# A change to a kernel

A Trainium2 kernel in raw Bass. Each change is traced through the code before it is run; then its result is given, and at the end why.

## The inputs

From the reference program:

~~~python
D_MODEL = 1024
BATCH = 1
SEQ = 256
DEPTH = 2
FOURIER_WIDTH = D_MODEL // 2
FOURIER_GROUPS = 4
CONV_WIDTH = D_MODEL // 2
CONV_KERNEL = 31
HEAD_DIM = 64
N_Q_HEADS = D_MODEL // HEAD_DIM
N_KV_HEADS = N_Q_HEADS // 4
WINDOW = 128
BLOCK = 128
ROPE_THETA = 10000.0
N_EXPERTS = 16
EXPERT_FF = D_MODEL
CAPACITY_FACTOR = 2
EPS = 1e-6
N_EVEN = (DEPTH + 1) // 2
N_ODD = DEPTH // 2
F32 = jnp.float32
D_FF = 2816
Q_BLOCK = 128
N_BRANCH = 3
SB_HEADS = 8
SB_HD = 64
MLA_HEADS = 8
MLA_NOPE = 64
MLA_ROPE = 32
MLA_V = 64
MLA_Q_LORA = 256
MLA_KV_LORA = 128
NSA_HEADS = 8
NSA_GROUPS = 2
NSA_REP = NSA_HEADS // NSA_GROUPS
NSA_HD = 64
CMP_LEN = 32
CMP_STRIDE = 16
CMP_HIDDEN = 128
SLC_LEN = 64
SLC_TOPK = 16
SLC_Q_CHUNK = 64
WIN = 512
FORCE_SCORE = 1e3
NEG_INF = -1e30
SB_W = SB_HEADS * SB_HD
NSA_KV_W = NSA_GROUPS * NSA_HD
N_IN = sum(IN_SIZES)
_drawn_inputs = setup_inputs
def setup_inputs(seed=0):
    out = dict(first_inputs(seed))
    for name, value in second_inputs(seed + 1).items():
        if name != "x":
            out[name + "_2"] = value
    return out
def setup_inputs(seed=0):
    import zlib
    import numpy as np
    out = dict(_drawn_inputs(seed))
    spreads = {}
    factors = {'mix_norm_g': 7.908,
     'ffn_norm_g': 4.654,
     'conv_b': 5.565,
     'conv_ln_g': 8.0,
     'conv_ln_b': 8.0,
     'attn_sink': 8.0,
     'router_b': 8.0,
     'mla_q_norm_2': 8.0,
     'mla_kv_norm_2': 5.108,
     'mla_qk_gain_q_2': 8.0,
     'mla_qk_gain_k_2': 8.0,
     'nsa_q_gain_2': 8.0,
     'nsa_k_gain_2': 8.0}
    for name, (base, spread) in spreads.items():
        noise = np.random.default_rng([zlib.crc32(name.encode()), seed]).standard_normal(out[name].shape)
        drawn = base * np.exp(spread * noise) if base else spread * noise
        out[name] = __import__('jax').numpy.asarray(drawn.astype(out[name].dtype))
    for name, factor in factors.items():
        out[name] = (out[name] * factor).astype(out[name].dtype)
    return out
~~~

## The kernel

This version passes the check below. Parts that the changes do not touch are left out, as marked.

~~~python
import itertools
import math
import numpy as np
import concourse.bass as bass
from concourse import mybir
from concourse.alu_op_type import AluOpType as ALU
F32 = mybir.dt.float32
I32 = mybir.dt.int32
F32R = mybir.dt.float32r
ACT = mybir.ActivationFunctionType
AX = mybir.AxisListType
P = 128
S = 256
TT = S // P
D = 1024
KT = D // P
# ... lines 17 to 27 left out
HD = 64
CMP_N = (S - 32) // 16 + 1
C_SBQ, C_SBK, C_SBV, C_CQ, C_CKV, C_KR = 0, 512, 1024, 1536, 1792, 1920
C_NQ, C_CK, C_CV, C_SK, C_SV, C_WK, C_WV, C_GATE, C_MERGE = 1952, 2464, 2592, 2720, 2848, 2976, 3104, 3232, 3256
SLOT = 2048
# ... lines 33 to 40 left out
class Event:
    def __init__(self, nc, name, keys):
        self.name, self.sem, self.n = name, nc.alloc_semaphore("s_" + name), 0
        self.place = {key if type(key) is tuple else (key,): i + 1 for i, key in enumerate(keys)}
    def at(self, *key):
        key = key[0] if len(key) == 1 and type(key[0]) is tuple else key
        return self.sem, self.place[key]
    def inc(self, *key):
        key = key[0] if len(key) == 1 and type(key[0]) is tuple else key
        self.n += 1
        assert self.place[key] == self.n, (self.name, key, self.place[key], self.n)
        return self.sem, 1
class Line:
    def __init__(self, nc, name):
        self.sem, self.n, self.now = nc.alloc_semaphore("s_own_" + name), 0, None
    def own(self):
        self.n += 1
        self.now = (self.sem, self.n)
        return self.sem, 1
    def ev(self, event, *key):
        step = event.inc(*key)
        self.now = event.at(*key)
        return step
def keys(*dims):
    return list(itertools.product(*[range(d) if type(d) is int else d for d in dims]))
def run(steps):
    for _ in steps:
        pass
# ... lines 69 to 85 left out
def constants():
# ... lines 87 to 121 left out
        ok[:, g, g, :] = valid
# ... lines 123 to 128 stand in the diff
        ("mla_q_norm_2", 4), ("mla_kv_norm_2", 2), ("cmp_pos_k_2", 64), ("cmp_pos_v_2", 64)]
# ... lines 130 to 132 left out
    out, at = {}, 0
# ... lines 134 to 160 left out
    return np.ascontiguousarray(np.concatenate([np.asarray(x[n]).reshape(1, k) for n, k in ROWS], 1))
# ... lines 162 to 180 left out
    return np.ascontiguousarray(np.concatenate([t[name] for name, _ in SPECTRUM], 1), dtype=np.float32)
def build(nc, A, consts, n_col, n_row):
    T, V, C, G, Y = nc.tensor, nc.vector, nc.scalar, nc.gpsimd, nc.sync
# ... lines 184 to 191 left out
    hT = sb("hT", KT, S)
    gates_at = -(-nc.sbuf_base // 32) * 32
# ... lines 194 to 198 left out
    stat = sb("stat", 64)
    off, at = {}, 0
# ... lines 201 to 212 left out
    psum = nc.alloc_psum_tensor("psum", [P, 8, 512], F32)
    arena_r = nc.alloc_sbuf_tensor_at("arena_r", [P, ARENA], F32R, offset=arena_at)
# ... lines 215 to 220 stand in the diff
        return const_sb[:, a:a + n]
# ... lines 222 to 232 left out
    class Room:
        def __init__(self, plain, rounded, size, at=0):
            self.plain, self.rounded, self.size, self.top = plain, rounded, size, at
        def take(self, *shape, rounded=False):
            a, n = self.top, int(np.prod(shape))
            self.top += n
            assert self.top <= self.size, self.top
            return shaped((self.rounded if rounded else self.plain)[:, a:a + n], shape)
    def arena_from(at):
        return Room(arena, arena_r, ARENA, at)
# ... lines 243 to 284 left out
    at_.qT, at_.kT, at_.oT = r.take(8, S), r.take(4, S), r.take(8, S)
# ... lines 286 to 313 left out
    ff.hT = r.take(KT, 2 * S, rounded=True)
# ... lines 315 to 319 left out
    mx = Space()
    a = arena_from(0)
    cut_bufs[("mi", 0)] = cut_bufs[("mi", 1)] = [(a.take(SLOT, rounded=True), a.take(SLOT, rounded=True)) for _ in range(2)]
    mx.hT_high, mx.hT_low = a.take(KT, S, rounded=True), a.take(KT, S, rounded=True)
    a, r = arena_from(0), lent_from(0)
    mx.oT = a.take(3, 4, S)
    mark_o = a.top
    mx.nq, mx.kv = a.take(TT, 512), a.take(TT, 512)
    mx.mla_sums, mx.nsa_sums = a.take(TT, 8), a.take(TT, 8)
    mx.vm = a.take(TT, 8, HD)
    mark_mla = a.top
    mx.mqT, mx.mkT = a.take(8, S), a.take(8, S)
    mark_prep = a.top
    mx.merge, mx.low = r.take(3, TT, D), r.take(TT, 416)
    mx.ckT, mx.cvT = r.take(S), r.take(S)
    mx.gates = r.take(TT, 24)
    mark_sb = r.top
    mx.sqT, mx.skT, mx.sv = r.take(4, S), r.take(4, S), r.take(TT, 512)
    mx.z, mx.sp = r.take(2, 3 * P), r.take(2, 3 * P)
    mx.cT, mx.qm, mx.km = a.take(3, S), a.take(TT, 768), a.take(TT, 8, 96)
    mx.mt1, mx.mt2 = a.take(TT, 8, 16), a.take(TT, 8, 16)
    mx.kv5 = mx.kv.rearrange("p t (a b c) -> p t a b c", a=2, b=2)
# ... lines 342 to 353 stand in the diff
    mx.E, mx.pT = a.take(8, 32), a.take(8, P)
    a, r = arena_from(mark_o), lent_from(3 * TT * D)
    mx.y, mx.prod = a.take(TT, D), a.take(2, 512)
    a = arena_from(mark_mla)
    cut_bufs[("mo", 0)] = cut_bufs[("mo", 1)] = [(a.take(SLOT, rounded=True), a.take(SLOT, rounded=True)) for _ in range(2)]
    mx.oT_high, mx.oT_low = r.take(3, 4, S, rounded=True), r.take(3, 4, S, rounded=True)
    r = lent_from(3 * TT * D)
    mx.yT_high, mx.yT_low = r.take(KT, S, rounded=True), r.take(KT, S, rounded=True)
    class E:
        pass
    E.inputs, E.cols_in = nc.alloc_semaphore("s_inputs"), nc.alloc_semaphore("s_cols_in")
    E.ident_in, E.x_in = nc.alloc_semaphore("s_ident_in"), nc.alloc_semaphore("s_x_in")
    E.cond_a = Event(nc, "cond_silu", keys(1))
    E.cond_v = Event(nc, "cond", ["zero", 0])
    E.mod_half = Event(nc, "mod_products", keys(4, 6, 2))
    E.mod_part = Event(nc, "mod_parts", keys(4, 6))
    E.mod_cols = Event(nc, "mod_columns", [(m, c) for m in range(4) for c in range(2 if m == 2 else 1)])
    E.mod_biased = Event(nc, "mod_biased", [(m, c) for m in range(4) for c in range(2 if m == 2 else 1)])
    E.mod_gate = Event(nc, "mod_gate", [(m, n) for m in (0, 1, 3) for n in range(2)])
    E.gate_out = Event(nc, "gate_rows", [(m, n) for m in (0, 1, 2, 3) for n in range(2)])
    E.spread_v, E.spread_p = Event(nc, "spread_wide", keys(1)), Event(nc, "spread_products", keys(1))
    split_shift, split_gain, routed = (0, 2), (5, 6, 7, 8, 9, 10), (1, 3)
    E.x_new = Event(nc, "x_new", keys(11, (0, "half", 1)))
    E.norm_act = Event(nc, "norm_act", keys(11, ("sqrt0", "x0", "sqrt1", "x1")))
    E.norm_r0 = Event(nc, "norm_r0", keys(11))
    E.norm_dve = Event(nc, "norm_dve", keys(11, ("tail", "r1", "x1")))
    E.hT_pe = Event(nc, "hT_turned", [(u, k) for u in range(11) if u != 4 for k in range(KT)])
    E.hT_act = Event(nc, "hT_act", [(u, k) for u in range(4) for k in range(KT) if k % 2])
    E.hT_high = Event(nc, "hT_high", [(u, k) for u in range(11) if u in split_shift + split_gain for k in range(KT)])
    E.hT_dve = Event(nc, "hT_dve", [(u, k) for u in range(11) if u != 4 for k in range(KT) if u not in routed or k % 2 == 0])
    E.gained = Event(nc, "gained", keys(4))
    E.hT_whole = Event(nc, "hT_whole", [(u, k) for u in (6, 9) for k in (0, 4, 5, 6, 1, 2, 3, 7)])
    E.hT_sum = Event(nc, "hT_sum", [(u, k) for u in split_shift for k in range(0, KT, 2)])
# ... lines 387 to 389 left out
    E.cut_high, E.cut_low = Event(nc, "cut_high", pieces), Event(nc, "cut_low", pieces)
    final = {(st, c, n - 1) for st, c, n in stages if st != "mi"} | {("mo", c, p) for c in range(2) for p in (1, 3, 5)}
    products = {"fc": 6, "at": 6, "ff": FT, "mi": 9, "mo": 0}
    E.cut_used = Event(nc, "cut_multiplied", [(st, c, p) for st, c, n in stages for p in range(products[st], n)
                                              if (st, c, p) not in final])
    E.rows = Event(nc, "rows_product", [(st, c, p, b) for st, c, n in stages for p in range(n) if (st, c, p) in final
                                        for b in range(4)])
    E.fc_pe = Event(nc, "fc_pe", ["gate0", "gate1", "value0", "value1", "taps", ("f", 0), ("f", 1), "ahead", ("f", 2), ("f", 3), *[("back", j) for j in range(4)],
                                    "mean"] + [("ch", g) for g in range(4)] + ["var"] + [("seq", g) for g in range(4)])
    E.fc_act = Event(nc, "fc_act", [("sig", n) for n in range(TT)] + ["w", "wx"] + [("uf", n) for n in range(4)] +
                     [("conv", n) for n in range(4)] + [("mid", g) for g in range(4)] + [("std", 0)] + [("yf", g) for g in range(4)] +
                     [(s, n) for n in range(4) for s in ("silu", "yc")])
    E.fc_dve = Event(nc, "fc_dve", [("glu", n) for n in range(TT)] + ["gw"] +
# ... lines 403 to 409 stand in the diff
    E.at_turn = Event(nc, "at_turned", keys(12))
    E.at_even, E.at_odd = Event(nc, "at_even", keys(6)), Event(nc, "at_odd", keys(6))
    E.at_o_high, E.at_o_low = Event(nc, "at_o_high", keys(4)), Event(nc, "at_o_low", keys(4))
    E.rt_pe = Event(nc, "router_pe", keys(2, ["logits", "turn", "aff", "slots"] + [("first", n) for n in range(4)] + ["ret"] +
                                          [("gather", k) for k in range(KT)]))
    E.rt_dve = Event(nc, "router_dve", keys(2, [("xn_low", 0), ("xn_low", 1), "logits", "max", "aff", "slots", "slot_tok", "sel0",
                                                "sel"] + [("first", n) for n in (0, 2)] + ["gated", "ret"] +
                                            [("xg", k) for k in (0, 2, 4, 6)]))
    E.rt_act = Event(nc, "router_act", keys(2, [("xn_high", 0), ("xn_high", 1), "exp"] + [("first", n) for n in (1, 3)] +
                                            [("xg", k) for k in (1, 3, 5, 7)]))
# ... lines 420 to 438 left out
    E.probs = Event(nc, "probs", keys(n_unit))
# ... lines 440 to 446 stand in the diff
    E.filled = Event(nc, "filled", keys(2, 8, TT))
# ... lines 448 to 453 left out
    E.ml_pe = Event(nc, "mla_pe", keys(2, [("c", k) for k in range(3)] + [("q", n) for n in range(4)] +
                                       [("kv", n) for n in range(4)] + [("qT", h) for h in range(8)] + [("kT", h) for h in range(8)]))
    E.ml_act = Event(nc, "mla_act", keys(2, ["sqrt"] + [("v", n) for n in range(4)] + ["q_sqrt"] +
                                         [("qT", h) for h in range(1, 8, 2)] + ["k_sqrt"] + [("kT", h) for h in range(1, 8, 2)]))
# ... lines 458 to 466 stand in the diff
    E.cs_pe = Event(nc, "cmp_scores", keys(2, TT, ("s", "turn", "o")))
# ... lines 468 to 476 left out
    got = {}
# ... lines 478 to 499 left out
    def quad_piece(w, kp):
        rows = w[kp // 2 * 512:(kp // 2 + 1) * 512, :].rearrange("(p k) n -> p (k n)", p=P)
        return lambda s: s[:, 0:2 * D], rows[:, kp % 2 * 2 * D:(kp % 2 + 1) * 2 * D]
    def cols_chunk(w, c0, n, nk=KT, at=0):
        return (lambda s: s[:, at:at + nk * n].rearrange("p (k n) -> p k n", k=nk),
                w[:, c0:c0 + n].rearrange("(k p) n -> p k n", p=P))
    def half_chunk(w, h, c0, n):
        return (lambda s: s[:, 0:4 * n].rearrange("p (k n) -> p k n", k=4),
                w[h * 512:(h + 1) * 512, c0:c0 + n].rearrange("(k p) n -> p k n", p=P))
    at_chunks = [2, 0, 1]
# ... lines 510 to 516 stand in the diff
            n = turn[0]
            turn[0] = (n + 1) % turn[1]
            if owner[n] is not None:
                Y.wait_ge(*owner[n])
            for view, src in pieces:
                Y.dma_start(view(ring_sb[:, n, :]), src).then_inc(slot_sem[n], 16)
                landed[n] += 16
            owner[n] = freed
            got[name] = (ring_sb[:, n, :], slot_sem[n], landed[n])
# ... lines 526 to 530 left out
        def piece(st, c, p, *pieces):
            load((st, c, p), E.cut_low.at(st, c, p, 1), *pieces)
# ... lines 533 to 550 left out
        def swiglu(call, wi, wo):
            for f in range(FT):
                piece("ff", call, f, cols_chunk(wi, f * P, P), cols_chunk(wi, D_FF + f * P, P, at=KT * P))
            for k0 in range(0, FT, 2):
                piece("ff", call, FT + k0 // 2, rows_piece(wo, k0, 2))
        def fill_loads(layer, i):
# ... lines 557 to 587 stand in the diff
                    piece("mo", layer, 2 * i + h, rows_piece(A[name][layer], 2 * h, 2))
            for i in range(4):
                piece("mo", layer, 6 + i, rows_piece(A["w_out_2"][layer], 2 * i, 2))
        Y.dma_start(col_sb[:, :], A["cols"]).then_inc(E.cols_in, 16)
        Y.dma_start(const_sb[:, 0:2 * P], A["consts"][:, 0:2 * P]).then_inc(E.ident_in, 16)
        modulation(0, 0, 4)
        Y.dma_start(x[:, :, :], A["x"].rearrange("a (t p) d -> p (a t) d", p=P)).then_inc(E.x_in, 16)
# ... lines 595 to 639 left out
    def tensor_program():
        def mm(out, lhsT, rhs, start, stop, **kw):
            return T.matmul(out, lhsT, rhs, start=start, stop=stop, **kw)
        def tp(out, in_):
            k = in_.shape[0]
            return T.transpose(out, in_, ident[0:k, 0:k])
# ... lines 646 to 651 left out
        def stay_busy(n, bank):
            for _ in range(n):
                mm(psum[:, bank, :], busy_r[:, 0:P], busy_r[:, :], True, True)
# ... lines 655 to 1123 left out
        def mla_prepare(l):
# ... lines 1125 to 1154 left out
            for v, dst, ready in ((mx.qm, "qT", "q"), (mx.km.rearrange("p t h d -> p t (h d)"), "kT", "k")):
# ... lines 1156 to 1163 left out
                for h in range(8):
# ... lines 1165 to 1167 left out
                    i.then_inc(*E.ml_pe.inc(l, (dst, h)))
                    left[turn] = E.ml_act.at(l, (dst, h)) if h % 2 else E.ml_dve.at(l, (dst, h))
                    turn += 1
# ... lines 1171 to 1199 stand in the diff
                    yield
# ... lines 1201 to 1203 left out
            T.wait_ge(*E.ns_dve.at(l, "roped"))
            for k in range(KT):
                if k >= 3:
                    T.wait_ge(*(E.ns_act.at(l, ("T", k - 3)) if (k - 3) % 2 else E.ns_dve.at(l, ("T", k - 3))))
                for t in range(TT):
# ... lines 1209 to 1218 stand in the diff
                for h in range(8):
# ... lines 1220 to 1239 left out
        def mixer(l):
            u = norm_of_mix[l]
            high, low = mx.hT_high, mx.hT_low
            to_hT(u)
            for n in range(10):
# ... lines 1245 to 1249 left out
                if n >= 4:
                    T.wait_ge(*(E.mi_act.at(l, ("f", n - 4)) if n % 2 else E.mi_dve.at(l, ("f", n - 4))))
                elif n:
                    T.wait_ge(*E.hT_whole.at(u, 3 + n))
                for k in range(KT):
                    if n == 0:
                        T.wait_ge(*E.hT_dve.at(u, k))
                        if k == 4:
                            T.wait_ge(*E.cut_low.at("mi", l, 0, 1))
# ... lines 1259 to 1265 stand in the diff
                    for k in range(4):
                        for t in range(TT):
                            tok = slice(t * P, (t + 1) * P)
# ... lines 1269 to 1282 stand in the diff
            def fillers():
                for n in range(8):
                    slots = [got["fill", l, n, s] for s in range(2)]
                    for t in range(TT):
                        if n + t:
                            T.wait_ge(*(E.filled.at(l, n, 0) if t else E.filled.at(l, n - 1, 1)))
                        for s, (slot, *landed) in enumerate(slots):
                            if t == 0:
                                T.wait_ge(*landed)
# ... lines 1292 to 1297 left out
                                    yield
# ... lines 1299 to 1305 stand in the diff
                yield from compressed(l)
# ... lines 1307 to 1311 left out
            T.wait_ge(*E.ml_act.at(l, ("kT", 7)))
            T.wait_ge(*E.ml_dve.at(l, ("kT", 6)))
# ... lines 1314 to 1373 left out
    def scalar_program():
        def af(out, a, f, **kw):
            return C.activation(out, a, f, **kw)
        def cut(st, c, p, half=None, freed=None):
            slot, *landed = got[st, c, p]
            part = slice(0, SLOT) if half is None else slice(half * SLOT // 2, (half + 1) * SLOT // 2)
# ... lines 1380 to 1574 left out
        def attention(units, base, score_banks=((0, 1), (2, 3)), turn_banks=(4, 5), out_bank=6, bufs=None, late=None, after=None):
# ... lines 1576 to 1584 left out
            def back(u, n):
# ... lines 1586 to 1588 left out
                for kt in range(u["keys"]):
                    C.wait_ge(*E.turned.at(base + n, kt))
                    src = psum[:, turn_banks[kt % len(turn_banks)], :].rearrange("p (j c) -> p j c", j=4)
# ... lines 1592 to 1606 left out
        def windowed():
            high, low = mix_parts
# ... lines 1609 to 1616 left out
            def turned(i, b):
                k = at_turns[i]
                C.wait_ge(*E.at_turn.at(i))
                dst = at_.qT[:, k, :] if k < 8 else at_.kT[:, k - 8, :]
# ... lines 1621 to 1663 left out
        def stick_breaking(l):
            for n in range(4):
# ... lines 1666 to 1674 left out
                if n < 3:
                    C.preload_act_table(ACT.Softplus)
                yield
# ... lines 1678 to 1683 stand in the diff
                turn = 4 + n
                C.wait_ge(*E.ml_dve.at(l, ("k", n)))
                src = psum[:, 4 + turn % 3, :].rearrange("p (h d) -> p h d", d=P)
                af(mx.vm[:, n // 2, 4 * (n % 2):4 * (n % 2) + 4, :], src[:, :, HD:P], ACT.Copy).then_inc(*act.ev(E.ml_act, l, ("v", n)))
            yield
            turn = 8
            for name, dst, key in (("q", mx.mqT, "qT"), ("k", mx.mkT, "kT")):
                yield
                C.wait_ge(*E.ml_dve.at(l, name + "_var"))
                af(mx.mla_sums, mx.mla_sums, ACT.Sqrt).then_inc(*act.ev(E.ml_act, l, name + "_sqrt"))
# ... lines 1694 to 1696 left out
                for h in range(8):
                    if h % 2:
                        C.wait_ge(*E.ml_pe.at(l, (key, h)))
                        af(dst[0:96, h, :], psum[0:96, 4 + turn % 3, 0:S], ACT.Copy).then_inc(*act.ev(E.ml_act, l, (key, h)))
                    turn += 1
# ... lines 1702 to 1716 stand in the diff
                C.wait_ge(*E.ns_dve.at(l, ("var", n)))
                sums = mx.nsa_sums[:, :, 0:heads]
                af(sums, sums, ACT.Sqrt).then_inc(*act.ev(E.ns_act, l, ("sqrt", n)))
# ... lines 1720 to 1724 left out
            for k in range(1, KT, 2):
                C.wait_ge(*E.ns_pe.at(l, k))
                dst = mx.qT[:, k, :] if k < 4 else mx.kT[:, k - 4, :]
# ... lines 1728 to 1736 left out
        def mixer(l):
# ... lines 1738 to 1741 left out
            for n in range(10):
# ... lines 1743 to 1745 left out
                    continue
# ... lines 1747 to 1761 stand in the diff
                    for t in range(TT):
# ... lines 1763 to 1766 left out
                        dst = (mx.nq, mx.kv)[n][:, t, :] if n < 2 else mx.merge[:, (n - 2) // 2, t, n % 2 * 512:(n % 2 + 1) * 512]
                        af(dst, psum[:, 7, :], ACT.Copy).then_inc(*act.ev(E.filled, l, n, t))
# ... lines 1769 to 1775 stand in the diff
                yield from compressed(l)
# ... lines 1777 to 1781 left out
            def o_high(br):
                af(mx.oT_high[:, br], mx.oT[:, br], ACT.Copy).then_inc(*act.ev(E.o_high, l, br))
# ... lines 1784 to 1826 left out
    def vector_program():
# ... lines 1828 to 1835 left out
        def cp(out, a):
            return V.tensor_copy(out, a)
# ... lines 1838 to 1842 left out
        def cut(st, c, p, half=None):
            slot = got[st, c, p][0]
            high, low = parts(st, c, p)
            part = slice(0, SLOT) if half is None else slice(half * SLOT // 2, (half + 1) * SLOT // 2)
# ... lines 1847 to 2159 left out
        def windowed():
# ... lines 2161 to 2218 left out
            def o_low(hg):
                part = slice(2 * hg, 2 * hg + 2)
# ... lines 2221 to 2228 left out
        def swiglu(call, norm, layer):
# ... lines 2230 to 2240 left out
            for f in range(FT):
# ... lines 2242 to 2244 left out
                src = psum[:, 4 + 2 * (f % 2):6 + 2 * (f % 2), :].rearrange("p b (a s) -> p b s a", a=2)
# ... lines 2246 to 2273 left out
        def stick_breaking(l):
            for n in range(4):
# ... lines 2276 to 2285 left out
                cp(mx.oT[:, 0, n, :], psum[:, 2, 0:S]).then_inc(*dve.ev(E.sb_o, l, n))
        def mla_prepare(l):
# ... lines 2288 to 2290 left out
            V.wait_ge(*E.mi_act.at(l, ("t", 1)))
            V.wait_ge(*dve.now)
            for j, (a, n_) in enumerate(two):
                alone(tt(tmp[:, :, 0:n_], mx.low[:, :, a:a + n_], mx.low[:, :, a:a + n_], ALU.mult))
# ... lines 2295 to 2300 stand in the diff
                i = tt(mx.low[:, :, a:a + n_], mx.low[:, :, a:a + n_], deep(sums[:, :, j], n_), ALU.mult)
            i.then_inc(*dve.ev(E.ml_dve, l, "low"))
            yield
            for k in range(3):
                V.wait_ge(*E.ml_pe.at(l, ("c", k)))
                g = col("mla_q_norm_2", l * 2 + k, 1) if k < 2 else col("mla_kv_norm_2", l, 1)
                ts(mx.cT[:, k, :], psum[:, 4 + k, 0:S], g).then_inc(*dve.ev(E.ml_dve, l, ("c", k)))
            for n in range(4):
                V.wait_ge(*E.ml_pe.at(l, ("q", n)))
                cp(mx.qm[:, n // 2, n % 2 * 384:(n % 2 + 1) * 384], psum[:, 4 + n % 3, 0:384]).then_inc(*dve.ev(E.ml_dve, l, ("q", n)))
            yield
            for n in range(4):
                V.wait_ge(*E.ml_pe.at(l, ("kv", n)))
                src = psum[:, 4 + (4 + n) % 3, :].rearrange("p (h d) -> p h d", d=P)
# ... lines 2315 to 2321 left out
            for v, gname, dst, name, key in ((mx.qm, "mla_qk_gain_q_2", mx.mqT, "q", "qT"),
# ... lines 2323 to 2334 left out
                for h in range(8):
                    if h % 2 == 0:
                        V.wait_ge(*E.ml_pe.at(l, (key, h)))
                        cp(dst[0:96, h, :], psum[0:96, 4 + turn % 3, 0:S]).then_inc(*dve.ev(E.ml_dve, l, (key, h)))
                    turn += 1
# ... lines 2340 to 2347 stand in the diff
                        view = src[o:o + 64, 16 * half:16 * half + 240].rearrange("p (n i) -> p i n", i=16)
                        pos = col(pe_name, l * 32 + half * 16, 16)[o:o + 64]
                        i = tt(mx.TB[o:o + 64, half * 16:(half + 1) * 16, g, 0:CMP_N], view,
                               pos.unsqueeze(2).broadcast_to([64, 16, CMP_N]), ALU.add)
                        if g + half < 2:
# ... lines 2353 to 2370 stand in the diff
            alone(tt(kc, kc, row("nsa_k_gain_2", l * HD, HD)[0:32], ALU.mult))
            alone(rope(rr[:, 0:32], rr[:, 32:64], kc[:, 0:32], kc[:, 32:64], K("cos_cmp")[0:32], K("sin_cmp")[0:32],
# ... lines 2373 to 2386 stand in the diff
            for t in range(TT):
                v4 = mx.nq[:, t, :].rearrange("p (h d) -> p h d", d=HD)
# ... lines 2389 to 2398 left out
                if t:
                    i.then_inc(*dve.ev(E.ns_dve, l, "roped"))
                yield
            for k in range(0, KT, 2):
# ... lines 2403 to 2408 stand in the diff
            ok = K("cmp_ok").rearrange("p (t g n) -> p t g n", t=TT, g=2)
            add = K("cmp_add").rearrange("p (t g n) -> p t g n", t=TT, g=2)
# ... lines 2411 to 2436 left out
        def mixer(l):
# ... lines 2438 to 2443 left out
            for n in range(10):
                if n % 2 == 0:
                    next(pieces)
                    if n == 0:
                        whole_hT(u, scale, (1, 2, 3, 7))
# ... lines 2449 to 2466 stand in the diff
            weave(iter(()), 0, (attention(mla_units, 8 + 12 * l, [(0, 1)], [2], 3, mx.bufs), STEPS_B[1]), (nsa_all(), STEPS_B[2]))
# ... lines 2468 to 2513 left out
        V.wait_ge(*landed)
        V.wait_ge(*E.norm_act.at(4, "x0"))
        tt(x[:, 0, :], xn[:, 0, :], slot[:, 0:D], ALU.mult).then_inc(*dve.ev(E.x_new, 4, 0))
        for key, at, half in (("half", E.norm_act.at(4, "x1"), slice(0, 512)), (1, E.norm_dve.at(4, "x1"), slice(512, D))):
            V.wait_ge(*at)
            tt(x[:, 1, half], xn[:, 1, half], slot[:, half], ALU.mult).then_inc(*dve.ev(E.x_new, 4, key))
        for layer in range(2):
            swiglu(2 * layer, "ffn1_norm_2", layer)
# ... lines 2522 to 2530 stand in the diff
    vector_program()
# ... lines 2532 to 2546 left out
def declare(nc, arrays):
    A = {}
    for n, a in arrays.items():
        A[n] = nc.dram_tensor("in_" + n, a.shape, mybir.dt.from_np(a.dtype), kind="ExternalInput").ap()
    A["out"] = nc.dram_tensor("out_dram", (1, S, D), F32, kind="ExternalOutput").ap()
    return A
def kernel(**inputs):
# ... lines 2554 to 2557 left out
    A = declare(nc, arrays)
# ... lines 2559 to 2561 left out
~~~

## The check

Each version is built for the chip and then run in the instruction-level simulator with its race detector on. The run must end, and the outputs must be finite and agree with the reference within bounds. A version can fail by a data race, a semaphore race, a deadlock, NaN or inf, wrong values, a read of memory that it has not written, or a refusal by the build. The simulator fills memory that was never written with NaN and refuses most reads of bytes that still belong to an earlier tile.

## Change 1, to the kernel above

~~~diff
--- before.py
+++ after.py
@@ -123,6 +123,7 @@
     ok = ok.reshape(S, 64)
     c["cmp_ok"] = _tiles(ok)
     c["cmp_add"] = _tiles(np.where(ok > 0, 0.0, NEG))
+    c["stack"] = np.tile(np.eye(32), (4, 1))
     return {k: np.ascontiguousarray(v, dtype=np.float32) for k, v in c.items()}
 COLS = [("c", 8), ("mix_norm_g", 16), ("ffn_norm_g", 16), ("ada_b", 96), ("conv_b", 4),
         ("conv_ln_g", 4), ("conv_ln_b", 4), ("ffn1_norm_2", 16), ("mix_norm_2", 16), ("ffn2_norm_2", 16),
@@ -215,6 +216,8 @@
     xn_r = nc.alloc_sbuf_tensor_at("xn_r", [P, TT, D], F32R, offset=xn_at)
     lent_r = nc.alloc_sbuf_tensor_at("lent_r", [P, LENT * SLOT], F32R, offset=ring_at + (N_SLOT - LENT) * SLOT * 4)
     busy_r = nc.alloc_sbuf_tensor_at("busy_r", [P, 512], F32R, offset=gates_at)
+    EARLY = 2 * D - 512
+    early_f = nc.alloc_sbuf_tensor_at("early_f", [P, EARLY], F32, offset=gates_at + 512 * 4)
     lent_f = ring_sb[:, N_SLOT - LENT:, :].rearrange("p n c -> p (n c)")
     def K(name):
         a, n = off[name]
@@ -342,12 +345,12 @@
     r = lent_from(mark_sb)
     mx.bufs = [(r.take(4, S), r.take(2, 4, P), r.take(32)) for _ in range(2)]
     a = arena_from(mark_prep)
-    mx.kc, mx.vc, mx.kcT = a.take(HD), a.take(HD), a.take(32)
     mx.qT, mx.kT = a.take(4, S), a.take(4, S)
     mark_nsa = a.top
-    mx.TB, mx.hsb, mx.hTs = a.take(32, 2, 16), a.take(P), a.take(32)
-    mx.ct1, mx.ct2, mx.rr = a.take(32), a.take(32), a.take(HD)
-    a = arena_from(mark_nsa)
+    e = Room(early_f, None, EARLY)
+    mx.TB, mx.hsb, mx.hTs = e.take(32, 2, 16), e.take(P), e.take(2, 32)
+    mx.kc, mx.vc, mx.kcT = e.take(HD), e.take(HD), e.take(32)
+    mx.ct1, mx.ct2, mx.rr = e.take(32), e.take(32), e.take(HD)
     mx.qn, mx.kd = a.take(TT, 512), a.take(TT, 4, 2, HD)
     mx.nt1, mx.nt2 = a.take(8, 32), a.take(8, 32)
     a = arena_from(mark_nsa)
@@ -403,7 +406,7 @@
                      [("cen", 0), ("sq", 0), ("var", 0)] + [("norm", n) for n in range(4)] + [("yf", g) for g in range(4)] +
                      [("yc", n) for n in range(4)])
     E.spectrum_in = nc.alloc_semaphore("s_spectrum_in")
-    E.zeroed = Event(nc, "pool_zeroed", [("TB", 0), ("TB", 1)])
+    E.zeroed = Event(nc, "pool_zeroed", ["TB"])
     E.qkv = Event(nc, "qkv", keys(6))
     E.at_dve = Event(nc, "at_dve", ["ang", "abs"] + [(s, n) for n in range(3) for s in ("raw", "rope")])
     E.at_act = Event(nc, "at_act", ["sin", "cos"])
@@ -440,7 +443,7 @@
     E.turned, E.probs_T = Event(nc, "probs_turned", unit_parts), Event(nc, "probs_T", unit_parts)
     E.pv = Event(nc, "pv", keys(n_unit))
     E.o_out = Event(nc, "o_out", keys(n_unit))
-    E.mi_pe = Event(nc, "mi_pe", keys(2, [("f", n) for n in range(10)] + [("t", n) for n in range(4)] + ["gates"]))
+    E.mi_pe = Event(nc, "mi_pe", keys(2, [("f", n) for n in range(10)] + [("t", n) for n in range(4)]))
     E.mi_act = Event(nc, "mi_act", keys(2, [("f", n) for n in range(1, 10, 2)] + [("t", n) for n in range(2)] + ["gates"]))
     E.mi_dve = Event(nc, "mi_dve", keys(2, [("f", n) for n in range(0, 10, 2)] + [("t", n) for n in range(2)]))
     E.fill = Event(nc, "fill", keys(2, 8, TT, 2))
@@ -458,9 +461,9 @@
     E.ml_dve = Event(nc, "mla_dve", keys(2, ["var", "low", ("c", 0), ("c", 1), ("c", 2)] + [("q", n) for n in range(4)] +
                                          [("k", n) for n in range(4)] + ["q_var", "q"] + [("qT", h) for h in range(0, 8, 2)] +
                                          ["k_var", "k"] + [("kT", h) for h in range(0, 8, 2)]))
-    E.cm_pe = Event(nc, "cmp_pe", keys(2, [(s, c) for c in range(2) for s in ("h0", "h1", "turn", "out")] + ["kcT"]))
-    E.cm_act = Event(nc, "cmp_act", keys(2, [("gelu", 0), ("gelu", 1), "sqrt"]))
-    E.cm_dve = Event(nc, "cmp_dve", keys(2, [(s, c) for c in range(2) for s in ("TB", "hT", "out")] + ["var", "dup", "kcT"]))
+    E.cm_pe = Event(nc, "cmp_pe", keys(2, [(s, c) for c in range(2) for s in ("h0", "h1", "turn")] + ["out", "kcT"]))
+    E.cm_act = Event(nc, "cmp_act", keys(2, [(s, c) for c in range(2) for s in ("hsb", "gelu")] + ["sqrt"]))
+    E.cm_dve = Event(nc, "cmp_dve", keys(2, [("TB", 0), ("TB", 1), "out", "var", "dup", "kcT"]))
     E.ns_act = Event(nc, "nsa_act", keys(2, [("sqrt", n) for n in range(3)] + [("T", k) for k in (1, 3, 5, 7)]))
     E.ns_dve = Event(nc, "nsa_dve", keys(2, [("var", n) for n in range(3)] + ["roped"] + [("T", k) for k in (0, 2, 4, 6)]))
     E.ns_pe = Event(nc, "nsa_pe", keys(2, KT))
@@ -510,7 +513,8 @@
     at_turns = [8, 9, 10, 11, 0, 1, 2, 3, 4, 5, 6, 7]
     fill_cols = [C_NQ, C_SK] + [C_MERGE + br * D + n * 512 for br in range(3) for n in range(2)]
     mi_features = [C_SBQ, C_SBQ + 256, C_SBK, C_SBK + 256, C_CK]
-    mi_tokens = [(C_SBV, 512), (C_CQ, 416)]
+    mi_tokens = [(C_SBV, 512), (C_CQ, 440)]
+    LOW_W, GATE_W = 416, 24
     def sync_program():
         turn, landed, owner = [0, N_SLOT], [0] * N_SLOT, [None] * N_SLOT
         def load(name, freed, *pieces):
@@ -557,31 +561,33 @@
             for h in range(2):
                 load(("fill", layer, i, h), E.fill.at(layer, i, 1, h), half_chunk(A["w_in_2"][layer], h, fill_cols[i], 512))
         def compress_loads(layer, c):
-            w1, w2 = (("cmp_wk1_2", "cmp_wk2_2"), ("cmp_wv1_2", "cmp_wv2_2"))[c]
+            w1 = ("cmp_wk1_2", "cmp_wv1_2")[c]
             for part in range(2):
                 src = A[w1][layer, part * D:(part + 1) * D, :].rearrange("(i d) h -> d i h", d=HD)
                 load(("cmp1", layer, c, part), E.cm_pe.at(layer, (f"h{part}", c)),
                      (lambda s: s[0:64, :].rearrange("p (i h) -> p i h", i=16), src),
                      (lambda s: s[64:128, :].rearrange("p (i h) -> p i h", i=16), src))
-            load(("cmp2", layer, c), E.cm_pe.at(layer, ("out", c)), (lambda s: s[:, 0:HD], A[w2][layer]))
+        def low_and_gates(w, h):
+            width, rows = LOW_W + GATE_W, w[h * 512:(h + 1) * 512, :]
+            return [(lambda s, a=a, n=n: s[:, 0:4 * width].rearrange("p (k n) -> p k n", k=4)[:, :, a:a + n],
+                     rows[:, c0:c0 + n].rearrange("(k p) n -> p k n", p=P)) for a, c0, n in ((0, C_CQ, LOW_W), (LOW_W, C_GATE, GATE_W))]
         def mixer(layer):
             w = A["w_in_2"][layer]
             for i, c0 in enumerate(mi_features):
                 piece("mi", layer, i, cols_chunk(w, c0, 2 * P))
-            for i, (c0, n) in enumerate(mi_tokens):
-                for h in range(2):
-                    piece("mi", layer, 5 + 2 * i + h, half_chunk(w, h, c0, n))
-            load(("gates", layer), E.mi_pe.at(layer, "gates"), cols_chunk(w, C_GATE, 24))
+            for h in range(2):
+                piece("mi", layer, 5 + h, half_chunk(w, h, C_SBV, 512))
+                compress_loads(layer, h)
+            for h in range(2):
+                piece("mi", layer, 7 + h, *low_and_gates(w, h))
+            load(("uq", layer), E.ml_pe.at(layer, ("q", 3)),
+                 (lambda s: s[:, 0:1536].rearrange("p (k n) -> p k n", k=2), A["mla_w_uq_2"][layer].rearrange("(k p) n -> p k n", p=P)),
+                 (lambda s: s[:, 1536:1536 + HD], A["cmp_wk2_2"][layer]),
+                 (lambda s: s[:, 1536 + HD:1536 + 2 * HD], A["cmp_wv2_2"][layer]))
             fill_loads(layer, 0)
-            load(("uq", layer), E.ml_pe.at(layer, ("q", 3)),
-                 (lambda s: s[:, 0:1536].rearrange("p (k n) -> p k n", k=2), A["mla_w_uq_2"][layer].rearrange("(k p) n -> p k n", p=P)))
             load(("ukv", layer), E.ml_pe.at(layer, ("kv", 3)), (lambda s: s[:, 0:D], A["mla_w_ukv_2"][layer]))
             fill_loads(layer, 1)
-            fill_loads(layer, 2)
-            compress_loads(layer, 0)
-            fill_loads(layer, 3)
-            compress_loads(layer, 1)
-            for i in range(4, 8):
+            for i in range(2, 8):
                 fill_loads(layer, i)
             for i, name in enumerate(("proj_sb_2", "proj_mla_2", "proj_nsa_2")):
                 for h in range(2):
@@ -1171,29 +1177,29 @@
                     if h % 3 == 2:
                         yield
         def compress(l):
+            yield
             for c in range(2):
-                yield
                 T.wait_ge(*E.cm_dve.at(l, ("TB", c)))
                 for part in range(2):
                     slot, *landed = got["cmp1", l, c, part]
                     T.wait_ge(*landed)
                     for n in range(16):
-                        ii = part * 16 + n
-                        i = mm(psum[0:32, 4, 0:P], mx.TB[:, ii].rearrange("p g n -> p (g n)"), slot[:, n * P:(n + 1) * P],
-                               ii == 0, ii == 31)
+                        ii, j = part * 16 + n, n % 4
+                        i = mm(psum[32 * j:32 * j + 32, 6, 0:P], mx.TB[:, ii].rearrange("p g n -> p (g n)"),
+                               slot[:, n * P:(n + 1) * P], ii < 4, ii >= 28, tile_position=(0, 32 * j))
                     i.then_inc(*E.cm_pe.inc(l, (f"h{part}", c)))
                 yield
+                T.wait_ge(*E.cm_act.at(l, ("hsb", c)))
+                mm(psum[:, 7, c * 32:(c + 1) * 32], mx.hsb, K("stack"), True, True).then_inc(*E.cm_pe.inc(l, ("turn", c)))
+            yield
+            slot, *landed = got["uq", l]
+            T.wait_ge(*landed)
+            for c in range(2):
                 T.wait_ge(*E.cm_act.at(l, ("gelu", c)))
-                tp(psum[:, 5, 0:32], mx.hsb[0:32, :]).then_inc(*E.cm_pe.inc(l, ("turn", c)))
-                yield
-                slot, *landed = got["cmp2", l, c]
-                T.wait_ge(*landed)
-                T.wait_ge(*E.cm_dve.at(l, ("hT", c)))
-                mm(psum[0:32, 6, 0:HD], mx.hTs, slot[:, 0:HD], True, True).then_inc(*E.cm_pe.inc(l, ("out", c)))
+                at = 1536 + c * HD
+                i = mm(psum[0:32, 7, (1 + c) * HD:(2 + c) * HD], mx.hTs[:, c, :], slot[:, at:at + HD], True, True)
+            i.then_inc(*E.cm_pe.inc(l, "out"))
             yield
-            stay_busy(6, 5)
-            T.wait_ge(*E.cm_dve.at(l, "dup"))
-            tp(psum[:, 5, 0:32], mx.hsb[0:32, :]).then_inc(*E.cm_pe.inc(l, "kcT"))
         def nsa_prepare(l):
             for _ in range(3):
                 for _ in range(4):
@@ -1209,10 +1215,12 @@
                     src = mx.qn[:, t, k * P:(k + 1) * P] if k < 4 else mx.kd[:, t, k - 4].rearrange("p a d -> p (a d)")
                     i = tp(psum[:, 4 + k % 3, t * P:(t + 1) * P], src)
                 i.then_inc(*E.ns_pe.inc(l, k))
+            T.wait_ge(*E.cm_dve.at(l, "dup"))
+            tp(psum[:, 5, S:S + 32], mx.hsb[0:32, :]).then_inc(*E.cm_pe.inc(l, "kcT"))
             yield
         def compressed(l):
             T.wait_ge(*E.ns_act.at(l, ("T", 7)))
-            T.wait_ge(*E.ns_dve.at(l, ("T", 6)))
+            T.wait_ge(*E.cm_dve.at(l, "kcT"))
             for t in range(TT):
                 if t:
                     T.wait_ge(*E.cs_dve.at(l, t - 1, "pT"))
@@ -1259,7 +1267,8 @@
                     i = mm3(psum[:, b, 0:S], cut_part("mi", l, p, (k * 2 + f) * P, P), (high[:, k, :], low[:, k, :]),
                             k == 0, k == KT - 1)
                 i.then_inc(*E.mi_pe.inc(l, ("f", n)))
-            T.wait_ge(*E.hT_whole.at(u, KT - 1))
+            squeezed = compress(l)
+            next(squeezed)
             for i2, (c0, width) in enumerate(mi_tokens):
                 for h in range(2):
                     T.wait_ge(*E.cut_low.at("mi", l, 5 + 2 * i2 + h, 1))
@@ -1269,14 +1278,9 @@
                             i = mm3(psum[:, 2 * i2 + t, 0:width], (high[:, 4 * h + k, tok], low[:, 4 * h + k, tok]),
                                     cut_part("mi", l, 5 + 2 * i2 + h, k * width, width), h + k == 0, h * 4 + k == KT - 1)
                     i.then_inc(*E.mi_pe.inc(l, ("t", 2 * i2 + h)))
-            slot, *landed = got["gates", l]
-            T.wait_ge(*landed)
-            T.wait_ge(*E.mi_dve.at(l, ("f", 8)))
-            for t in range(TT):
-                for k in range(KT):
-                    i = mm(psum[:, 4, t * 24:t * 24 + 24], hT[:, k, t * P:(t + 1) * P], slot[:, k * 24:(k + 1) * 24],
-                           k == 0, k == KT - 1)
-            i.then_inc(*E.mi_pe.inc(l, "gates"))
+                    next(squeezed)
+            T.wait_ge(*E.hT_whole.at(u, KT - 1))
+            T.wait_ge(*E.cm_dve.at(l, "out"))
             T.wait_ge(*E.mi_act.at(l, "gates"))
             T.wait_ge(*E.mi_dve.at(l, ("t", 1)))
             filled = [0]
@@ -1299,7 +1303,6 @@
                         filled[0] += 1
                         yield
             def nsa_all():
-                yield from compress(l)
                 while filled[0] < 2 * TT:
                     next(fill)
                 yield from nsa_prepare(l)
@@ -1678,6 +1681,8 @@
         def mla_prepare(l):
             C.wait_ge(*E.ml_dve.at(l, "var"))
             af(mx.mla_sums[:, :, 0:2], mx.mla_sums[:, :, 0:2], ACT.Sqrt).then_inc(*act.ev(E.ml_act, l, "sqrt"))
+            C.wait_ge(*E.cm_dve.at(l, "var"))
+            af(stat[0:32, 0:1], stat[0:32, 0:1], ACT.Sqrt).then_inc(*act.ev(E.cm_act, l, "sqrt"))
             yield
             yield
             for n in range(4):
@@ -1702,15 +1707,18 @@
                     if h % 3 == 2:
                         yield
         def compress(l):
-            for c in range(2):
-                yield
+            def summed(c):
                 C.wait_ge(*E.cm_pe.at(l, ("h1", c)))
-                af(mx.hsb[0:32, :], psum[0:32, 4, 0:P], ACT.Gelu_apprx_tanh).then_inc(*act.ev(E.cm_act, l, ("gelu", c)))
-                yield
-                yield
+                af(mx.hsb, psum[:, 6, 0:P], ACT.Copy).then_inc(*act.ev(E.cm_act, l, ("hsb", c)))
+            def gelu(c):
+                C.wait_ge(*E.cm_pe.at(l, ("turn", c)))
+                af(mx.hTs[:, c, :], psum[:, 7, c * 32:(c + 1) * 32], ACT.Gelu_apprx_tanh).then_inc(*act.ev(E.cm_act, l, ("gelu", c)))
+            summed(0)
             yield
-            C.wait_ge(*E.cm_dve.at(l, "var"))
-            af(stat[0:32, 0:1], stat[0:32, 0:1], ACT.Sqrt).then_inc(*act.ev(E.cm_act, l, "sqrt"))
+            gelu(0)
+            summed(1)
+            gelu(1)
+            yield
         def nsa_prepare(l):
             for n, heads in ((0, 8), (1, 2), (2, 2)):
                 yield
@@ -1747,15 +1755,18 @@
                 dst, sc = (mx.sqT[:, n, :], HD ** -0.5) if n < 4 else (mx.skT[:, n - 4, :], 1.0) if n < 8 else (mx.cvT, 1.0)
                 C.wait_ge(*E.mi_pe.at(l, ("f", n)))
                 af(dst, psum[:, 4 + n % 4, 0:S], ACT.Copy, scale=sc).then_inc(*act.ev(E.mi_act, l, ("f", n)))
-            for i2, (c0, width) in enumerate(mi_tokens):
+            C.preload_act_table(ACT.Gelu_apprx_tanh)
+            squeezed = compress(l)
+            for i2 in range(2):
                 next(pieces)
                 next(pieces)
+                next(squeezed)
+                if i2:
+                    C.preload_act_table(ACT.Sigmoid)
                 C.wait_ge(*E.mi_pe.at(l, ("t", 2 * i2 + 1)))
-                dst = (mx.sv, mx.low)[i2][:, 1, :]
-                af(dst, psum[:, 2 * i2 + 1, 0:width], ACT.Copy).then_inc(*act.ev(E.mi_act, l, ("t", i2)))
-            C.preload_act_table(ACT.Sigmoid)
-            C.wait_ge(*E.mi_pe.at(l, "gates"))
-            af(mx.gates, psum[:, 4, 0:48].rearrange("p (t n) -> p t n", t=TT), ACT.Sigmoid).then_inc(*act.ev(E.mi_act, l, "gates"))
+                dst, width = ((mx.sv, 512), (mx.low, LOW_W))[i2]
+                af(dst[:, 1, :], psum[:, 2 * i2 + 1, 0:width], ACT.Copy).then_inc(*act.ev(E.mi_act, l, ("t", i2)))
+            af(mx.gates, psum[:, 2:4, LOW_W:LOW_W + GATE_W], ACT.Sigmoid).then_inc(*act.ev(E.mi_act, l, "gates"))
             filled = [0]
             def fillers():
                 for n in range(8):
@@ -1769,7 +1780,6 @@
                         filled[0] += 1
                         yield
             def nsa_all():
-                yield from compress(l)
                 while filled[0] < 2 * TT:
                     next(fill)
                 yield from nsa_prepare(l)
@@ -2295,6 +2305,7 @@
                 alone(red(sums[:, :, j], tmp[:, :, 0:n_], ALU.add))
                 i = ts(sums[:, :, j], sums[:, :, j], 1.0 / n_, EPS, ALU.mult, ALU.add)
             i.then_inc(*dve.ev(E.ml_dve, l, "var"))
+            squeezed_var(l)
             V.wait_ge(*E.ml_act.at(l, "sqrt"))
             alone(V.reciprocal(sums[:, :, 0:2], sums[:, :, 0:2]))
             for j, (a, n_) in enumerate(two):
@@ -2340,8 +2351,13 @@
                     if h % 3 == 2:
                         yield
         def compress(l):
-            for c, (src, pe_name, dst) in enumerate(((mx.ckT, "cmp_pos_k_2", mx.kc), (mx.cvT, "cmp_pos_v_2", mx.vc))):
-                V.wait_ge(*(E.cm_pe.at(l, ("h1", 0)) if c else E.zeroed.at("TB", l)))
+            for c, (src, pe_name) in enumerate(((mx.ckT, "cmp_pos_k_2"), (mx.cvT, "cmp_pos_v_2"))):
+                if c:
+                    V.wait_ge(*E.mi_act.at(l, ("f", 9)))
+                    V.wait_ge(*E.cm_pe.at(l, ("h1", 0)))
+                else:
+                    V.wait_ge(*dve.now)
+                    V.wait_ge(*E.zeroed.at("TB"))
                 for g in range(2):
                     o = 64 * g
                     for half in range(2):
@@ -2353,18 +2369,16 @@
                             i.then_inc(*dve.own())
                 i.then_inc(*dve.ev(E.cm_dve, l, ("TB", c)))
                 yield
-                yield
-                V.wait_ge(*E.cm_pe.at(l, ("turn", c)))
-                cp(mx.hTs, psum[:, 5, 0:32]).then_inc(*dve.ev(E.cm_dve, l, ("hT", c)))
-                yield
-                V.wait_ge(*E.cm_pe.at(l, ("out", c)))
-                cp(dst[0:32, :], psum[0:32, 6, 0:HD]).then_inc(*dve.ev(E.cm_dve, l, ("out", c)))
-            yield
+            V.wait_ge(*E.cm_pe.at(l, "out"))
+            cp(mx.kc[0:32, :], psum[0:32, 7, HD:2 * HD])
+            cp(mx.vc[0:32, :], psum[0:32, 7, 2 * HD:3 * HD]).then_inc(*dve.ev(E.cm_dve, l, "out"))
+        def squeezed_var(l):
             kc, rr = mx.kc[0:32, :], mx.rr[0:32, :]
-            V.wait_ge(*dve.now)
             alone(tt(rr, kc, kc, ALU.mult))
             alone(red(stat[0:32, 0:1], rr, ALU.add))
             ts(stat[0:32, 0:1], stat[0:32, 0:1], 1.0 / HD, EPS, ALU.mult, ALU.add).then_inc(*dve.ev(E.cm_dve, l, "var"))
+        def squeezed_key(l):
+            kc, rr = mx.kc[0:32, :], mx.rr[0:32, :]
             V.wait_ge(*E.cm_act.at(l, "sqrt"))
             alone(V.reciprocal(stat[0:32, 0:1], stat[0:32, 0:1]))
             alone(ts(kc, kc, stat[0:32, 0:1]))
@@ -2373,14 +2387,13 @@
                        mx.ct1[0:32], mx.ct2[0:32]))
             dup = mx.hsb[0:32, :].rearrange("p (a d) -> p a d", a=2)
             cp(dup, wide(rr, 2)).then_inc(*dve.ev(E.cm_dve, l, "dup"))
-            V.wait_ge(*E.cm_pe.at(l, "kcT"))
-            cp(mx.kcT, psum[:, 5, 0:32]).then_inc(*dve.ev(E.cm_dve, l, "kcT"))
         def nsa_prepare(l):
             tmp = xn[:, :, 0:512]
             V.wait_ge(*E.filled.at(l, 1, 1))
             cos, sin = (K(n).rearrange("p (t d) -> p t d", t=TT) for n in ("cos64", "sin64"))
             yield from head_norm(mx.nq, 8, HD, row("nsa_q_gain_2", l * HD, HD), mx.nsa_sums, tmp, (E.ns_dve, l, ("var", 0)),
                                  E.ns_act.at(l, ("sqrt", 0)))
+            squeezed_key(l)
             for br in range(2):
                 yield from head_norm(mx.kv5[:, :, br, 0, :], 2, HD, row("nsa_k_gain_2", l * HD, HD), mx.nsa_sums[:, :, 0:2],
                                      tmp[:, :, 0:P], (E.ns_dve, l, ("var", 1 + br)), E.ns_act.at(l, ("sqrt", 1 + br)))
@@ -2403,6 +2416,8 @@
                 V.wait_ge(*E.ns_pe.at(l, k))
                 dst = mx.qT[:, k, :] if k < 4 else mx.kT[:, k - 4, :]
                 cp(dst, psum[:, 4 + k % 3, 0:S]).then_inc(*dve.ev(E.ns_dve, l, ("T", k)))
+            V.wait_ge(*E.cm_pe.at(l, "kcT"))
+            cp(mx.kcT, psum[:, 5, S:S + 32]).then_inc(*dve.ev(E.cm_dve, l, "kcT"))
             yield
         def compressed(l):
             E4 = mx.E.rearrange("p (b a) n -> p b a n", b=2)
@@ -2449,18 +2464,21 @@
                     dst, sc = (mx.sqT[:, n, :], HD ** -0.5) if n < 4 else (mx.skT[:, n - 4, :], 1.0) if n < 8 else (mx.ckT, 1.0)
                     V.wait_ge(*E.mi_pe.at(l, ("f", n)))
                     ts(dst, psum[:, 4 + n % 4, 0:S], sc).then_inc(*dve.ev(E.mi_dve, l, ("f", n)))
-            for i2, (c0, width) in enumerate(mi_tokens):
+            squeezed = compress(l)
+            next(squeezed)
+            for i2 in range(2):
                 next(pieces)
                 next(pieces)
+                if i2 == 0:
+                    next(squeezed)
                 V.wait_ge(*E.mi_pe.at(l, ("t", 2 * i2 + 1)))
-                dst = (mx.sv, mx.low)[i2][:, 0, :]
-                cp(dst, psum[:, 2 * i2, 0:width]).then_inc(*dve.ev(E.mi_dve, l, ("t", i2)))
+                dst, width = ((mx.sv, 512), (mx.low, LOW_W))[i2]
+                cp(dst[:, 0, :], psum[:, 2 * i2, 0:width]).then_inc(*dve.ev(E.mi_dve, l, ("t", i2)))
+            run(squeezed)
             def nsa_all():
-                yield from compress(l)
                 yield from nsa_prepare(l)
                 yield from compressed(l)
             mla = mla_prepare(l)
-            V.wait_ge(*E.mi_pe.at(l, "gates"))
             next(mla)
             weave(iter(()), 0, (stick_breaking(l), STEPS_A[1]), (mla, STEPS_A[2]))
             V.wait_ge(*E.ml_act.at(l, ("kT", 7)))
@@ -2522,9 +2540,8 @@
             mixer(layer)
             swiglu(2 * layer + 1, "ffn2_norm_2", layer)
     def gpsimd_program():
-        for l in range(2):
-            G.wait_ge(*E.ml_pe.at(l, ("kT", 7)))
-            G.memset(mx.TB, 0.0).then_inc(*E.zeroed.inc("TB", l))
+        G.wait_ge(*E.x_new.at(3, 1))
+        G.memset(mx.TB, 0.0).then_inc(*E.zeroed.inc("TB"))
     sync_program()
     tensor_program()
     scalar_program()
~~~

### Trace

1. The hunks, in order.
- New constant `stack`, 128×32.
- `early_f`, 1536 fp32, at `gates_at + 2048` bytes.
- TB, hsb, hTs (now 2×32), kc, vc, kcT, ct1, ct2 and rr move into `early_f`; qn, kd, nt1, nt2 still start at `mark_nsa`.
- `zeroed` has one key; `mi_pe` loses "gates"; the `cm_*` keys are relisted.
- `mi_tokens[1]` widens to 440 = 416 + 24.
- Sync: cmp1 loads follow pieces 5 and 6, gate columns join pieces 7 and 8, w2 weights join the "uq" slot, "uq" moves before fill 0.
- Tensor `compress`: four column tiles in bank 6, a `stack` matmul and the outputs in bank 7. The kcT transpose moves to the end of `nsa_prepare`, bank 5, columns 256:288. `compress` is stepped inside the token loop.
- Scalar: a Sqrt of `stat` in `mla_prepare`, `summed` and `gelu`, Sigmoid from banks 2:4.
- Vector: `compress` moved and split into `squeezed_var` and `squeezed_key`.
- GpSimd: one memset after `x_new (3, 1)`.

2. Space. The room takes 1024 + 128 + 64 + 64 + 64 + 32 + 32 + 32 + 64 = 1504 words of 1536, so the assert holds. The "uq" slot ends at 1536 + 128 = 1664 and pieces 7 and 8 at 4·440 = 1760, both under 2048. The tensor beneath `gates_at` and its users are left out.

3. Generator steps. Tensor `compress` yields four times: at the start, after c=0, after turn 0 plus c=1, and after turn 1; a last yield follows "out". The calls number 1 + 4 = 5, and the fifth ends on that last yield. The order is: t0, h(c0), t1, turn0 and h(c1), t2, turn1, t3, out. Scalar takes two steps for two yields; vector takes two steps and `run`. The increments of `cm_pe`, `cm_act` and `cm_dve` come in key order. "sqrt" follows ("gelu", 1); "var", "dup", "kcT" follow "out".

4. Is there a wait cycle? Scalar runs: cut 6, cut 7, summed(0), copy t0, cut 8, gelu(0), summed(1), gelu(1), copy t1, gates. Vector runs: TB0, cut 6, cut 7, TB1 (needs h1,0), copy t0, cut 8, copy t1, out. Tensor h(c0) needs TB0, which precedes everything. h(c1) needs TB1, which needs only h1,0. Tensor t2 needs cut_low 7, which needs tensor t0, already issued. turn1 waits ("hsb", 1) after t2. Scalar reaches it after cuts 7 and 8, whose buffers were used by t0 and t1. t3 needs cut_low 8, available by then. No cycle appears. Ring: "uq" is needed at "out" and sits ten loads after piece 4, and every earlier load is freed by then-reachable events (cut_low, h0, h1), so this ring serves it.

5. Bank 6. The feature step n=6 used bank 6 and was read by vector ("f", 6). Tensor waits TB0, a later vector increment, before writing. For c=1 the overwrite follows the wait on ("hsb", 0), the scalar read of bank 6. The flags: ii=0..3 start quadrants 0..3, one each, and ii=28..31 stop them. The Trainium skill, "PSUM — Partial Sum Buffer", states that a start clears bits only in the quadrants written and that column tiles may share a bank, so four groups coexist. `stack` sums partitions m, m+32, m+64, m+96, giving the transposed hidden sum; Gelu follows the sum, as it must.

6. Bank 7 and hsb. turn0 writes after ("hsb", 0), which follows scalar's read ("f", 7). turn1 writes columns 32:64 after ("hsb", 1), which follows gelu(0) on scalar. `summed(1)` overwrites hsb after ("h1", 1), matmuls that complete after turn0. The "out" matmuls: the c=0 matmul waits only ("gelu", 0) and writes `psum[0:32, 7, 64:128]`, while gelu(1) reads `psum[:, 7, 32:64]`. Is gelu(1) known complete? Tensor's earlier waits are ("hsb", 1), cut_low 8 and the "uq" landing; all precede gelu(1) or are unrelated. The wait on ("gelu", 1) comes only at c=1, after the c=0 matmul. So a TensorE write and a ScalarE read touch bank 7, quadrant 0, with no semaphore between them. The same page states that disjoint columns of one bank and quadrant still collide. Between turn1 and this matmul lie the t3 matmuls (8 `mm3` calls of width 440), so overlap in time is unlikely, yet nothing orders it.

7. Banks 2 and 3. The Sigmoid now reads `psum[:, 2:4, 416:440]` on scalar after `mi_pe ("t", 3)`. Vector's `cp(dst[:, 0, :], psum[:, 2 * i2, 0:width])` for i2=1 reads bank 2, columns 0:416, after the same event. Before the change scalar read only banks 3 and 4 here. Does either wait for the other? Scalar's printed lines are the wait, the bank 3 copy, the Sigmoid; vector's are the wait and the copy. Neither names the other's event. Both reads cover all four quadrants of bank 2, and the PSUM page counts a ScalarE read against a VectorE read as a collision. The scalar copy of 416 elements lasts about as long as the vector copy, so the two bank 2 reads lie close together.

8. TB zeroing. Column 15 of each group is never written by vector (`0:CMP_N`, CMP_N = 15), so one memset serves both layers provided nothing else writes those bytes. Vector waits `zeroed "TB"` before TB0. In layer 1 the TB0 write follows layer 0's tensor reads through `cm_pe "out"`. Whether `x_new (3, 1)` follows the last use of the gate rows beneath `early_f` depends on lines left out.

9. `stat[0:32, 0:1]` now holds the key statistic from `squeezed_var` to `squeezed_key`, across stick-breaking and `mla_prepare`. The other users of `stat` are left out. `squeezed_var` lost `V.wait_ge(*dve.now)`, but the `alone` waits just before it cover the kc copy. The Sqrt waits "var" and the reciprocal waits "sqrt".

10. kcT. The transpose writes bank 5, columns 256:288, directly after k=7, which writes bank 4 + 7 % 3 = 5 and releases scalar's ("T", 7) copy of `psum[:, 5, 0:S]`. The only wait before the transpose is "dup", long met. The transpose is therefore unordered with that scalar read. Vector then reads bank 5 after `cm_pe "kcT"` with no wait on `ns_act ("T", 7)`. Scalar starts its copy on the completion of k=7, and vector starts one short transpose later, so the two reads of bank 5 overlap on nearly any schedule.

11. Removed waits. Vector's wait on `mi_pe "gates"` went; its data come through ("t", 3) and `mi_act ("t", 1)`. `compressed` now waits "kcT", which follows ("T", 6) on vector.

12. Weighing. Counts, shapes, flags and wait order hold, so neither a refusal nor a deadlock is expected. Unordered same-bank pairs exist in three banks: bank 2 (step 7), bank 7 (step 6) and bank 5 (step 10). The bank 2 and bank 7 pairs come first in layer 0; a bank 5 pair overlaps most surely. All are PSUM bank conflicts, so the run should fail as a data race.

Verdict before the run: it fails with a data race (chance of passing: 12 in 100).

### Result

The version failed with a data race.

~~~text
PsumBankConflict: PSUM bank conflict (core 0): PE WRITE(psum) and the earlier Activation READ(psum) both use PSUM bank 7, partitions 0-31, and nothing orders them: the earlier instruction is Activation instruction #378 and engine PE is only synchronized with Activation instructions through #377.
Prior Instruction I-13172 : ACT Activation wait:S[s_cmp_pe]>=6 out=[dt.float32@early_f_53_set+1184:[[1536, 128], [1, 32]]] in=[dt.float32@psum_set+3616:[[4096, 128], [1, 32]], 0, 1, 0] func=ActivationFunctionType.Gelu_apprx_tanh  update:S[s_cmp_act]++1
Current Instruction I-6685 :  PE Matmult wait:S[s_cmp_act]>=2 out=[dt.float32@psum_set+3648:[[4096, 32], [1, 64]]] in=[dt.float32@ring_set+5632:[[26624, 128], [1, 64]], dt.float32@early_f_53_set+1152:[[1536, 128], [1, 32]]] start_tensor_calc=True stop_tensor_calc=True tile_size=(128, 32) tile_position=(0, 0) 
~~~

## Trying a fix

Step 6 found it: element 3616 is bank 7, column 32, gelu(1)'s read; 3648 is column 64, the c=0 output matmul, whose `s_cmp_act` wait of 2 counts only ("gelu", 0). It needs ("gelu", 1), value 4. Steps 7 and 10 name unordered pairs in two more banks, mended too.

~~~diff
--- before.py
+++ after.py
@@ -1195,6 +1195,6 @@
             slot, *landed = got["uq", l]
             T.wait_ge(*landed)
+            T.wait_ge(*E.cm_act.at(l, ("gelu", 1)))
             for c in range(2):
-                T.wait_ge(*E.cm_act.at(l, ("gelu", c)))
                 at = 1536 + c * HD
                 i = mm(psum[0:32, 7, (1 + c) * HD:(2 + c) * HD], mx.hTs[:, c, :], slot[:, at:at + HD], True, True)
@@ -1217,4 +1217,5 @@
                 i.then_inc(*E.ns_pe.inc(l, k))
             T.wait_ge(*E.cm_dve.at(l, "dup"))
+            T.wait_ge(*E.ns_act.at(l, ("T", 7)))
             tp(psum[:, 5, S:S + 32], mx.hsb[0:32, :]).then_inc(*E.cm_pe.inc(l, "kcT"))
             yield
@@ -1767,4 +1768,5 @@
                 dst, width = ((mx.sv, 512), (mx.low, LOW_W))[i2]
                 af(dst[:, 1, :], psum[:, 2 * i2 + 1, 0:width], ACT.Copy).then_inc(*act.ev(E.mi_act, l, ("t", i2)))
+            C.wait_ge(*E.mi_dve.at(l, ("t", 1)))
             af(mx.gates, psum[:, 2:4, LOW_W:LOW_W + GATE_W], ACT.Sigmoid).then_inc(*act.ev(E.mi_act, l, "gates"))
             filled = [0]
~~~

Each wait puts the earlier bank access before the later one, and no event count or space total changes. gelu(1) needs only turn1, the vector copy only t3, and the scalar ("T", 7) copy only k=7; the tensor engine has issued all three by then, so a deadlock is unlikely. The remaining risk is a hidden conflict in left-out lines, around `stat` or the gate rows beneath `early_f`. A pass is more likely than not. Chance of passing: 76 in 100.

The patched version passed the check.

The pass confirms the three waits together; none was run alone, nor was the patched version run on a chip. Each orders a named conflict, so the patch cures. It gives up the overlap of Sigmoid with vector's bank 2 copy, and of the kcT transpose with scalar's last copy. What the forecast says of scalar's ("T", 7) copy rests on left-out lines.

## Why change 1 failed

The deciding rule is from the Trainium skill, "PSUM — Partial Sum Buffer": two engines on one bank and quadrant collide even at disjoint columns. Before the change the Gelu read bank 4 and the output matmul wrote bank 6, so the two could not meet in one bank. A chip is harmed whenever the accesses overlap in time, with status 1004 and mostly wrong reads (not run).

The trace in hindsight. The verdict of a data race was right, and step 6 decided it. Step 12 put the bank 2 and bank 7 pairs level; the message reports bank 7 and names neither of the others. Step 4 is false in "ten loads after piece 4": piece 5, two cmp1 loads, piece 6, two cmp1 loads, pieces 7 and 8, then "uq", makes nine. Step 4 is also false in saying that TB1 "needs only h1,0": it waits `mi_act ("f", 9)` as well, a feature copy that scalar makes before its token steps, so no cycle follows. Steps 4, 9 and 10 rested on left-out lines: `pieces`, `alone`, and the bank of scalar's ("T", 7) copy. The patched version keeps the single memset and the use of `stat`, which settles the doubts of steps 8 and 9 for the simulator only.

To carry over. When a change packs several stages into column ranges of one PSUM bank, check that waits order every two accesses to that bank by different engines that share a quadrant, reads against reads included. A wait for the producer of an instruction's own operand does not order it after another engine's access to other columns of the bank when that access comes after the producer.
